# A change to a kernel

A Trainium2 kernel in raw Bass. Each change is traced through the code before it is run; then its result is given, and at the end why.

## The inputs

From the reference program:

~~~python
D_MODEL = 1024
BATCH = 1
SEQ = 256
DEPTH = 2
GRID_W = 64
CTX_LEN = 256
N_MIXERS = 2
HEAD_DIM = 64
NORM_EPS = 1e-6
ATTN_SCALE = HEAD_DIM ** -0.5
A_HEADS = 16
A_KV_HEADS = 4
A_GROUP = A_HEADS // A_KV_HEADS
A_WIDTH = A_HEADS * HEAD_DIM
A_KV_WIDTH = A_KV_HEADS * HEAD_DIM
A_IN = 2 * A_WIDTH + 2 * A_KV_WIDTH
ROPE_THETA = 10000.0
ROPE_AXIS_DIM = HEAD_DIM // 2
ROPE_HALF = ROPE_AXIS_DIM // 2
Q_BLOCK = 128
B_HEADS = 16
B_WIDTH = B_HEADS * HEAD_DIM
B_IN = 4 * B_WIDTH
WIN_R = 8
WIN_C = 16
N_A_LAYERS = (DEPTH + N_MIXERS - 1) // N_MIXERS
N_B_LAYERS = DEPTH // N_MIXERS
N_HEADS = 16
HEAD_DIM_2 = D_MODEL // N_HEADS
MOBA_BLOCK = 256
MOBA_TOPK = 3
N_BUCKETS = 32
MAX_DISTANCE = 128
D_FF = 2816
N_EXPERTS = 8
TOP_K = 2
D_FF_EXPERT = 3584
N_DENSE = (DEPTH + 1) // 2
N_MOE = DEPTH // 2
RMS_EPS = 1e-6
NEG_BIG = -1e30
_drawn_inputs = setup_inputs
def setup_inputs(seed=0):
    out = dict(first_inputs(seed))
    for name, value in second_inputs(seed + 1).items():
        if name != "x":
            out[name + "_2"] = value
    return out
def setup_inputs(seed=0):
    import zlib
    import numpy as np
    out = dict(_drawn_inputs(seed))
    spreads = {}
    factors = {'norm_g': 8.0,
     'a_q_norm_g': 4.456,
     'a_k_norm_g': 8.0,
     'b_rpb': 34.095,
     'final_norm_2': 7.937}
    for name, (base, spread) in spreads.items():
        noise = np.random.default_rng([zlib.crc32(name.encode()), seed]).standard_normal(out[name].shape)
        drawn = base * np.exp(spread * noise) if base else spread * noise
        out[name] = __import__('jax').numpy.asarray(drawn.astype(out[name].dtype))
    for name, factor in factors.items():
        out[name] = (out[name] * factor).astype(out[name].dtype)
    return out
~~~

## The kernel

This version passes the check below. Parts that the changes do not touch are left out, as marked.

~~~python
from contextlib import ExitStack
import numpy as np
import concourse.bass as bass
from concourse import mybir
ALU = mybir.AluOpType
ACT = mybir.ActivationFunctionType
AX = mybir.AxisListType
F32 = mybir.dt.float32
F32R = mybir.dt.float32r
I32 = mybir.dt.int32
U32 = mybir.dt.uint32
P = 128
D = 1024
CH = D // P
TOK = 256
TT = TOK // P
# ... lines 17 to 19 left out
GRID_W = 64
GROWS = TOK // GRID_W
RPB_R, RPB_C = 15, 31
BUCKETS = 32
FF = 2816
EXP, FE = 8, 3584
UW = 2048
NRAW, NSPLIT = 3, 3
# ... lines 28 to 30 left out
EPS = 1e-6
T5W = 384
# ... lines 33 to 39 stand in the diff
VISITS = EXP + MAXOVER
# ... lines 41 to 46 stand in the diff
NEAR_RING = 6
V_NORM, V_BMOD, V_MIX, V_FFN, V_C, V_FINAL = 0, 16, 64, 80, 96, 112
NVEC = 120
def shape_constants():
    f = np.float32
    tok = np.arange(TOK)
# ... lines 53 to 65 left out
    n = np.maximum(TOK - 1 - np.arange(T5W), 0)
    large = 16 + (np.log(np.maximum(n, 1).astype(f) / f(16)) / f(np.log(8.0)) * f(16)).astype(np.int32)
    bucket = np.where(n < 16, n, np.minimum(large, BUCKETS - 1))
    onehot = (bucket[None, :] == np.arange(BUCKETS)[:, None]).astype(f)
# ... lines 70 to 88 stand in the diff
    ff1, ff3, ff2 = A["w1_2"][0], A["w3_2"][0], A["w2_2"][0]
    router = A["router_2"][0]
    units, at, unit_at = [], {}, {}
    def one_unit(name, w, cb, half):
        at.setdefault(name, len(units))
        unit_at[name, cb, half] = len(units)
        rows, cols = slice(half * 512, half * 512 + 512), slice(cb * 512, cb * 512 + 512)
# ... lines 96 to 125 left out
    def columns_by_half(name, w):
        at[name] = len(units)
        for half in range(2):
            for cb in range(2):
                unit_at[name, cb, half] = len(units)
                rows, cols = slice(half * 512, half * 512 + 512), slice(cb * 512, cb * 512 + 512)
# ... lines 132 to 207 left out
    def fill(st, j, part=None):
# ... lines 209 to 217 left out
    def pairs_at(j, part=None):
# ... lines 219 to 245 left out
    with top:
        semaphores = {}
        def sem(name):
            if name not in semaphores:
                semaphores[name] = top.enter_context(nc.semaphore(name))
            return semaphores[name]
        def sb(name, shape, dt=F32, ctx=top):
            return ctx.enter_context(nc.sbuf_tensor(name, shape, dt))
        bank = [top.enter_context(nc.psum_tensor(f"bank{i}", [P, 512], F32)) for i in range(8)]
        xs = sb("xs", [P, 2 * TT, D])
# ... lines 256 to 269 left out
        route = sb("route", [P, R_END])
# ... lines 271 to 317 left out
        lay_2 = ExitStack()
# ... lines 319 to 327 left out
            stick = sb("stick", [P, 4, 512], F32, weights_place)
        hid_s = sb("hid_s", [P, 2, 512], F32, lay_2)
# ... lines 330 to 336 stand in the diff
        act_f = sb("act_f", [P, WIDE, 512])
        xe = sb("xe", [P, CH, SLOTS])
        act_s = sb("act_s", [P, WIDE, 512])
        act_t = sb("act_t", [P, WIDE * FE // 4])
        y_row = sb("y_row", [P, WIDE, D // 4])
        pick = sb("pick", [P, TT, SLOTS])
        pick_g = sb("pick_g", [P, TT, WIDE * P])
        pick_gt = sb("pick_gt", [P, WIDE, TOK])
        current = sb("current", [P, 6])
        visits = sb("visits", [P, VISITS + 1, 6])
# ... lines 347 to 350 left out
        gates = sb("gates", [P, TT, 4])
        hot = sb("hot", [P, TT, 2, EXP])
        facts = sb("facts", [P, 6, EXP])
# ... lines 354 to 356 left out
        rank = sb("rank", [P, EXP])
        rank_tmp = sb("rank_tmp", [P, EXP, EXP])
        key = sb("key", [P, EXP])
        over_from = sb("over_from", [P, OVERS, EXP])
        over = sb("over", [P, OVERS, EXP])
        over_upto = sb("over_upto", [P, OVERS, EXP])
        over_at = sb("over_at", [P, OVERS, EXP])
        base_hot = sb("base_hot", [P, EXP, EXP])
        base_tmp = sb("base_tmp", [P, EXP, 6, EXP])
        over_hot = sb("over_hot", [P, MAXOVER, OVERS * EXP])
        over_of = sb("over_of", [P, MAXOVER, EXP])
        over_base = sb("over_base", [P, MAXOVER])
        over_tmp = sb("over_tmp", [P, MAXOVER, OVERS * EXP])
# ... lines 370 to 384 stand in the diff
            return vec_t[:, V_FFN + CH + c:V_FFN + CH + c + 1]
        def turned_token(t, half):
# ... lines 387 to 417 left out
        def result_bank(t, last=False):
# ... lines 419 to 443 left out
        def raw_unit_before(n):
            before = raw_place(n) - NRAW
# ... lines 446 to 564 left out
        def _(sp):
# ... lines 566 to 574 left out
            def load_near_bias(heads):
                rpb = A["b_rpb"].tensor
                for h in heads:
                    if h >= NEAR_RING:
                        before = h - NEAR_RING
                        sp.wait_ge(sem("b_bias_used"), 4 * (before // 2) + 3 + before % 2)
                    for t in range(TT):
                        for half in range(2):
                            r = 2 * t + 1 - half
                            src = bass.AP(rpb, h * RPB_R * RPB_C + (7 - r) * RPB_C + 15 - (GRID_W - 1),
                                          [[1, GRID_W], [RPB_C, GROWS], [1, GRID_W]])
                            dst = near_bias(h)[half * GRID_W:(half + 1) * GRID_W, t, :]
                            sp.dma_start(dst.rearrange("p (r c) -> p r c", r=GROWS), src)\
                              .then_inc(sem(f"near_landed_{h % NEAR_RING}"), 16)
            def load_t5_bias():
                sp.wait_ge(sem("t5_rows_stored"), 16)
                for h in range(HEADS):
                    for t, c0, n, dst in t5_bias(h):
                        src = bass.AP(scratch.tensor, h * T5W + P * (1 - t), [[1, P], [1, n]])
                        sp.dma_start(dst, src).then_inc(sem("t5_bias_landed"), 16)
            def load_expert_unit(n, e):
                kind, p, c = visit_units[n]
                if kind == 2:
                    q, chunks = hidden_rows[CH * p + c]
                    src = A["e_w2_2"][0, e, q * P:(q + chunks) * P, :]
                    width = chunks * D
                else:
                    first, width = PASSES[p][0], 4 * PASSES[p][1]
                    src = A["e_w1_2" if kind == 1 else "e_w3_2"][0, e, c * P:(c + 1) * P, first:first + width]
                src = src.rearrange("a (c p) n -> p (a c) n", p=P) if len(src.shape) == 3 else src.rearrange("(c p) n -> p c n", p=P)
                dst = ring_slot(n)[:, 0:width].rearrange("p (c n) -> p c n", c=src.shape[1])
# ... lines 606 to 642 left out
            last_visit = sp.value_load(ids[0:1, 15:16], min_val=EXP - 1, max_val=VISITS - 1)
# ... lines 644 to 653 left out
        def _(act):
# ... lines 655 to 658 left out
            rows = [(V_C, A["c"].rearrange("l (c p) -> (l c) p", p=P)),
# ... lines 660 to 760 left out
            def attention_by_two(st):
                plan = plans[st]
                ends, n = group_ends(st), len(plan)
                for j in range(n // 2 + 6):
# ... lines 765 to 783 left out
                    if u in ends:
                        p = ends[u]
                        act.wait_ge(*reached(st, "gated", p + 1))
                        nc.scalar.activation(attended(0, st, p), gated_half(p), ACT.Copy).then_inc(stage_sem["out_hi"], 1)
            def attention_b(evac):
                plan = plans["b"]
                for j in range(B_ROUNDS + 3):
# ... lines 791 to 793 left out
                    for u, i in ((2 * j - 2, 2 * j), (2 * j - 1, 2 * j + 1)):
                        if 0 <= u < len(plan):
# ... lines 796 to 798 left out
                            nc.scalar.activation(prob_t_slot(u), bank[T_BANK["b"][0]][:], ACT.Copy).then_inc(stage_sem["prob_t"], 1)
# ... lines 800 to 806 left out
                    if j % 2 and 0 <= (j - 3) // 2 < PAIRS:
                        p = (j - 3) // 2
                        act.wait_ge(*reached("b", "gated", p + 1))
                        nc.scalar.activation(attended(0, "b", p), gated_half(p), ACT.Copy).then_inc(stage_sem["out_hi"], 1)
            def attention_filled(st, evac):
# ... lines 812 to 817 left out
                for j in range(PAIRS + 3):
# ... lines 819 to 839 left out
                    if 0 <= j - 2 < PAIRS:
                        act.wait_ge(*reached(st, "gated", j - 1))
                        nc.scalar.activation(attended(0, st, j - 2), gated_half(j - 2), ACT.Copy).then_inc(stage_sem["out_hi"], 1)
# ... lines 843 to 877 left out
            def turn_a(cb):
                mods("a_in", cb)
                if 1 <= cb <= 3:
                    for tt in range(4):
                        j = 4 * (cb - 1) + tt
                        act.wait_ge(sem("a_qk_turned"), j + 1)
                        src = bank[4 + j % 3][:].rearrange("p (c t) -> p c t", c=4)
# ... lines 885 to 931 left out
            for j in range(HF):
# ... lines 933 to 939 left out
                nc.scalar.activation(hid_hi[:, j % 2, :], hid_f[:, j % 2, :], ACT.Copy).then_inc(sem("ff_hid_hi"), 1)
# ... lines 941 to 947 left out
            def squares(st, tiles, x_done, scratch):
                for t in range(tiles):
# ... lines 950 to 952 left out
                    nc.scalar.activation(scratch(t), xs[:, t, :], ACT.Square, accum_out=stat[:, t:t + 1]).then_inc(stage_sem["squares"], 1)
            for n, (half, t) in enumerate(((0, 0), (0, 1), (1, 0))):
                act.wait_ge(sem("n5_turned"), n + 1)
                nc.scalar.activation(turned_token(t, half), bank[4 + 2 * t + half][:], ACT.Copy).then_inc(sem("n5_turned_kept"), 1)
# ... lines 957 to 963 left out
            for t in range(TT):
                nc.scalar.activation(xs[:, TT + t, :], xs[:, TT + t, :], ACT.Copy, scale=stat[:, 8 + t:9 + t]).then_inc(sem("n5_h_ready"), 1)
            for b in (0, 2):
                act.wait_ge(sem("first_x_gathered"), b + 1)
                for c in (2 * b, 2 * b + 1):
# ... lines 969 to 975 stand in the diff
                    act.wait_ge(x_used, v * NV + 2 * CH * p + CH)
                    for t in range(groups):
                        ins = nc.scalar.activation(act_s[:, t, 0:width], bank[t][:, 0:width], ACT.Silu)
                    ins.then_inc(sem("act_s_ready"), 1)
                def turned(p):
                    width = PASSES[p][1]
                    act.wait_ge(sem("x_turned"), v * 2 + p + 1)
                    for t in range(groups):
                        ins = nc.scalar.activation(hidden_place(p, t), bank[3 + t][:, 0:width], ACT.Copy)
                    ins.then_inc(sem("act_t_ready"), 1)
                silu(0)
# ... lines 987 to 1015 stand in the diff
            squares("n6", TT, lambda t: (sem("x_added"), 4 * t + 4), lambda t: xs[:, TT + t, :])
            act.wait_ge(sem("y_gained"), 1)
            act.wait_ge(*reached("n6", "root", 1))
            nc.scalar.activation(xs[:, TT, :], xs[:, 0, :], ACT.Copy, scale=stat[:, 8:9]).then_inc(sem("y_done"), 1)
        @block.vector
        def _(dve):
# ... lines 1022 to 1027 left out
            def split(upto):
                while state["split"] < min(upto, NS):
# ... lines 1030 to 1034 left out
                    nc.vector.tensor_tensor(w_lo[:, split_slot(m), :], raw_unit(m),
                                            w_hi[:, split_slot(m), :].bitcast(F32), ALU.subtract).then_inc(lo_ready, 1)
# ... lines 1037 to 1085 left out
            def roots(st, tiles):
                dve.wait_ge(*reached(st, "squares", tiles))
                v, r = stat[:, 4:4 + tiles], stat[:, 8:8 + tiles]
                nc.vector.tensor_scalar(v, stat[:, 0:tiles], 1.0 / D, EPS, ALU.mult, ALU.add).then_inc(stage_sem["mean"], 1)
# ... lines 1090 to 1095 left out
            def late_norm(st):
                for c in range(CH):
                    dve.wait_ge(*reached(st, "h_hi", c + 1))
                    nc.vector.scalar_tensor_tensor(h_lo[:, c, 0:TOK], late_turned(c), late_gain(st, c), h_hi[:, c, 0:TOK].bitcast(F32),
                                                   ALU.mult, ALU.subtract).then_inc(stage_sem["h_lo"], 1)
# ... lines 1101 to 1119 left out
            def norm(st, tiles, scale, shift, read_before, midway=None, early=None):
# ... lines 1121 to 1126 left out
                def rest(c):
# ... lines 1128 to 1130 left out
                    nc.vector.tensor_tensor(h_lo[:, c, 0:width], work[:, c % 2, 0:width],
                                            h_hi[:, c, 0:width].bitcast(F32), ALU.subtract).then_inc(stage_sem["h_lo"], 1)
# ... lines 1133 to 1349 left out
            for cb in range(5):
# ... lines 1351 to 1359 left out
                for tt in range(4):
                    j = 4 * cb + tt
                    sq, qn = prob_t[:, 0, 0:w], work[:, 0, 0:w]
                    src = prob[:, j % 3, 0:w]
                    dst = qk_slot(j)
# ... lines 1365 to 1379 left out
                    kind = 0 if cb < 2 else 1
# ... lines 1381 to 1426 left out
            for t in range(TT):
                nc.vector.tensor_tensor(gained(t), xs[:, t, :], gate_b[:, 1, :], ALU.mult).then_inc(sem("f1_gained"), 1)
# ... lines 1429 to 1439 left out
            for pos in range(2):
                for i in range(4):
                    evacuate_qk("qkv0", pos, i, False)
                if pos == 0:
                    split(at["qkv0"] + 6)
                    dve.wait_ge(sem("f1_gained"), 2)
                    for t in range(TT):
                        nc.vector.tensor_scalar(xs[:, t, :], gained(t), r[:, t:t + 1], None, ALU.mult).then_inc(sem("f1_x_done"), 1)
# ... lines 1448 to 1510 left out
            nc.vector.tensor_scalar(token_id[:, 1:2], token_id[:, 0:1], float(P), None, ALU.add).then_inc(sem("token_id_ready"), 1)
# ... lines 1512 to 1517 left out
            def link(ins):
                then(ins, "dve_step")
            count = route[:, P:P + EXP]
# ... lines 1521 to 1526 left out
            nc.vector.tensor_tensor(xs[:, TT, :], xs[:, 0, :], gate_b[:, 0, :], ALU.mult).then_inc(sem("n5_h_ready"), 1)
            dve.wait_ge(*reached("n5", "squares", TT))
            nc.vector.tensor_scalar(stat[:, 4:4 + TT], stat[:, 0:TT], 1.0 / D, EPS, ALU.mult, ALU.add).then_inc(stage_sem["mean"], 1)
            nc.vector.tensor_tensor(xs[:, TT + 1, :], xs[:, 1, :], gate_b[:, 0, :], ALU.mult).then_inc(sem("n5_h_ready"), 1)
# ... lines 1531 to 1543 left out
            nc.vector.tensor_tensor(facts[:, 2:4, :], hot[:, :, 0, :], hot[:, :, 1, :], ALU.add).then_inc(sem("chosen"), 1)
            nc.vector.tensor_tensor(gates[:, :, 0], best[:, :, 1], best[:, :, 0], ALU.subtract).then_inc(sem("chosen"), 1)
# ... lines 1546 to 1550 left out
            slot_number = route[:, P:P + SLOTS]
# ... lines 1552 to 1562 left out
            by_rank = lambda ap: ap.unsqueeze(1).broadcast_to([P, EXP, EXP])
            by_over = lambda ap: ap.unsqueeze(1).broadcast_to([P, OVERS, EXP])
            by_extra = lambda ap: ap.unsqueeze(1).broadcast_to([P, MAXOVER, OVERS * EXP])
            link(nc.vector.tensor_copy(amount[:], bank[7][:, 448:448 + EXP]))
# ... lines 1567 to 1573 stand in the diff
            link(nc.vector.tensor_tensor(over_at[:], over_upto[:], over[:], ALU.subtract))
# ... lines 1575 to 1583 stand in the diff
            nc.vector.tensor_copy(ids[:], ids_f[:]).then_inc(sem("routed"), 1)
            link(nc.vector.tensor_tensor(over_tmp[:], over_hot[:], by_extra(flat(over_from[:])), ALU.mult))
            link(nc.vector.tensor_reduce(over_base[:], over_tmp[:], AX.X, ALU.add))
            link(nc.vector.tensor_reduce(over_of[:], over_hot[:].rearrange("p i (k e) -> p i e k", k=OVERS), AX.X, ALU.add))
# ... lines 1588 to 1590 left out
            link(nc.vector.tensor_reduce(visits[:, 0:EXP, :], base_tmp[:], AX.X, ALU.add))
            link(nc.vector.tensor_tensor(base_tmp[:, 0:MAXOVER], over_of[:].unsqueeze(2).broadcast_to([P, MAXOVER, 6, EXP]),
                                         facts[:].unsqueeze(1).broadcast_to([P, MAXOVER, 6, EXP]), ALU.mult))
# ... lines 1594 to 1614 stand in the diff
                dve.wait_ge(sem("current_ready"), v)
                for t in range(TT):
                    ins = nc.vector.tensor_scalar(pick[:, t, :], slot_number, current[:, t:t + 1], current[:, 2 + t:3 + t],
                                                  ALU.is_equal, ALU.mult)
                ins.then_inc(sem("pick_ready"), 1)
            def visit(v, groups, last):
                def gated(p):
                    width = PASSES[p][1]
                    dve.wait_ge(x_used, v * NV + 2 * CH * (p + 1))
                    dve.wait_ge(sem("act_s_ready"), v * 2 + p + 1)
# ... lines 1625 to 1646 stand in the diff
                gated(1)
                if not last:
                    dve.wait_ge(sem("x_gathered"), v * 2 + 2)
# ... lines 1650 to 1656 stand in the diff
                    for b in range(4):
# ... lines 1658 to 1668 stand in the diff
            dve.wait_ge(sem("last_gain_landed"), 16)
            def gain_row(t):
                dve.wait_ge(*reached("n6", "squares", t + 1))
                nc.vector.tensor_tensor(xs[:, t, :], xs[:, t, :], gate_b[:, 1, :], ALU.mult).then_inc(sem("y_gained"), 1)
            gain_row(0)
            dve.wait_ge(*reached("n6", "squares", TT))
            nc.vector.tensor_scalar(stat[:, 4:4 + TT], stat[:, 0:TT], 1.0 / D, EPS, ALU.mult, ALU.add).then_inc(stage_sem["mean"], 1)
# ... lines 1676 to 1678 left out
            nc.vector.tensor_scalar(xs[:, TT + 1, :], xs[:, 1, :], stat[:, 9:10], None, ALU.mult).then_inc(sem("y_done"), 1)
        @block.gpsimd
        def _(pool):
# ... lines 1682 to 1693 left out
            for w in range(2):
                pool.dma_start(gate_b[:, w, :], bass.AP(A["b_mod"].tensor, 2 * D, [[0, P], [1, D]])).then_inc(sem("gate_bias_landed"), 16)
            pool.wait_ge(sem("a_x_done"), 8)
            pool.dma_start(gate_b[:, 0, :], bass.AP(A["b_mod"].tensor, 5 * D, [[0, P], [1, D]])).then_inc(sem("gate_bias_1_landed"), 16)
# ... lines 1698 to 1701 left out
            for h in range(HEADS):
                pool.wait_ge(sem(f"near_landed_{h % NEAR_RING}"), 64 * (h // NEAR_RING + 1))
                b = near_bias(h).rearrange("p t (r c) -> p t r c", c=GRID_W)
                nc.gpsimd.tensor_tensor(b, b, near.unsqueeze(1).unsqueeze(1).broadcast_to([P, TT, GROWS, GRID_W]), ALU.add)\
# ... lines 1706 to 1717 stand in the diff
            pool.dma_start(gate_b[:, 0, :], bass.AP(A["ffn_norm_2"].tensor, D, [[0, P], [1, D]])).then_inc(sem("ffn_gain_landed"), 16)
            pool.dma_start(gate_b[:, 1, :], bass.AP(A["final_norm_2"].tensor, 0, [[0, P], [1, D]])).then_inc(sem("last_gain_landed"), 16)
            pool.dma_start(route[:], A["route"]).then_inc(sem("route_landed"), 16)
            pool.dma_start(router_w[:], router.rearrange("(c p) e -> p c e", p=P)).then_inc(sem("route_landed"), 16)
            root("n5", TT)
            def step(ins):
# ... lines 1724 to 1730 stand in the diff
            step(nc.gpsimd.tensor_tensor(gates[:, :, 2], gates[:, :, 2], minus_one[:, 0:TT], ALU.pow))
            step(nc.gpsimd.tensor_tensor(gates[:, :, 3], gates[:, :, 1], gates[:, :, 2], ALU.mult))
# ... lines 1733 to 1735 left out
            step(nc.gpsimd.tensor_tensor(hot_gate[:], hot[:, :, 1, :], gate_of(3), ALU.mult))
            nc.gpsimd.tensor_tensor(facts[:, 4:6, :], facts[:, 4:6, :], hot_gate[:], ALU.add).then_inc(sem("gates_ready"), 1)
            pool.wait_ge(sem("n5_h_ready"), 2 * TT)
# ... lines 1739 to 1774 stand in the diff
            def three(out_, a_hi, a_lo, b_hi, b_lo, start, stop):
                nc.tensor.matmul(out_, a_hi, b_hi, start=start, stop=False)
# ... lines 1777 to 1889 left out
            def out_pair(st, p, cb):
# ... lines 1891 to 1900 left out
                for t in range(TT):
                    tok = slice(t * P, (t + 1) * P)
# ... lines 1903 to 2061 left out
            rows = lambda n: [("rows", t) for t in range(n)]
# ... lines 2063 to 2121 left out
            def ff_out(j):
# ... lines 2123 to 2126 left out
                for half in range(2):
                    for t in range(TT):
                        for c in range(2):
                            tok = slice(c * TOK + t * P, c * TOK + (t + 1) * P)
# ... lines 2131 to 2180 left out
            before, every = route[:, 0:P], ones[:, 0:P]
            nc.tensor.matmul(bank[1][:, 0:TT * EXP], before, facts[:, 2:4, :].rearrange("p t e -> p (t e)"), start=True, stop=False)
            nc.tensor.matmul(bank[1][:, EXP:TT * EXP], every, facts[:, 2, :], start=False, stop=True).then_inc(sem("slots"), 1)
            amounts = bank[7][:, 448:448 + EXP]
            nc.tensor.matmul(amounts, every, facts[:, 2, :], start=True, stop=False)
            nc.tensor.matmul(amounts, every, facts[:, 3, :], start=False, stop=True).then_inc(sem("slots"), 1)
# ... lines 2187 to 2195 left out
            def visit(v, groups, last):
                def next_tokens():
                    pe.wait_ge(sem("pick_ready"), v + 2)
                    for t in range(TT):
                        ins = nc.tensor.matmul(bank[7][0:SLOTS, TOK:TOK + 1], pick[:, t, :], token_id[:, t:t + 1], start=t == 0, stop=t == TT - 1)
# ... lines 2201 to 2207 stand in the diff
                            ins = nc.tensor.transpose(bank[b][:, c * SLOTS:(c + 1) * SLOTS], slot_row[0:SLOTS, k * P:(k + 1) * P],
# ... lines 2209 to 2215 stand in the diff
                            ins = nc.tensor.transpose(bank[t][:, tok * P:(tok + 1) * P], pick_g[:, tok, t * P:(t + 1) * P], eye)
                    ins.then_inc(sem("pick_turned"), 1)
                def turn(p):
                    pe.wait_ge(sem("act_f_ready"), v * 2 + p + 1)
                    for t in range(groups):
# ... lines 2221 to 2234 stand in the diff
                    if (kind, p, c) == (1, 0, 0):
                        pe.wait_ge(sem("xe_ready_act"), v + 1)
                        pe.wait_ge(sem("xe_ready_dve"), v + 1)
                    if (kind, p, c) == (1, 1, 0):
                        pe.wait_ge(sem("act_s_ready"), v * 2 + 1)
                    if (kind, p, c) == (3, 1, 0):
# ... lines 2241 to 2247 stand in the diff
                    pe.wait_ge(x_landed[n % RING], v * (16 * NV // RING) + 16 * (n // RING + 1 + (n % RING < NFIRST)))
                    w = ring_slot(n)
                    if kind == 2:
# ... lines 2251 to 2256 left out
                    else:
                        width = PASSES[p][1]
                        for t in range(groups):
                            for g in range(4):
                                ins = nc.tensor.matmul(bank[t if kind == 1 else 3 + t][g * TILE:(g + 1) * TILE, 0:width],
                                                       xe[:, c, t * TILE:(t + 1) * TILE], w[:, g * width:(g + 1) * width],
                                                       start=c == 0, stop=c == CH - 1)
# ... lines 2264 to 2270 stand in the diff
                        if tok == 0 and t:
                            pe.wait_ge(sem("last_y_ready_dve"), t)
                        for b in range(4):
                            part = slice(b * TILE, (b + 1) * TILE)
                            ins = nc.tensor.matmul(bank[4 * tok + b][:, 0:TOK], pick_gt[part, t, tok * P:(tok + 1) * P], y_row[part, t, :],
# ... lines 2276 to 2286 stand in the diff
INPUTS = ["x", "c", "ctx", "c_ctx", "norm_g", "w_mod", "b_mod", "a_w_in", "a_q_norm_g", "a_k_norm_g", "a_w_out", "b_w_in",
          "b_rpb", "b_w_out", "final_norm_g", "w_qkv_2", "w_o_2", "mixer_norm_2", "ffn_norm_2", "rel_bias_2", "w1_2", "w3_2",
          "w2_2", "router_2", "e_w1_2", "e_w3_2", "e_w2_2", "final_norm_2"]
def kernel(**inputs):
# ... lines 2291 to 2295 left out
    A = {k: nc.dram_tensor("in_" + k, a.shape, mybir.dt.from_np(a.dtype), kind="ExternalInput").ap() for k, a in arrays.items()}
# ... lines 2297 to 2300 left out
~~~

## The check

Each version is built for the chip and then run in the instruction-level simulator with its race detector on. The run must end, and the outputs must be finite and agree with the reference within bounds. A version can fail by a data race, a semaphore race, a deadlock, NaN or inf, wrong values, a read of memory that it has not written, or a refusal by the build. The simulator fills memory that was never written with NaN and refuses most reads of bytes that still belong to an earlier tile. The race detector takes semaphore waits and drains, with what follows from them, as order. Queue order serves between TensorE's matmuls and transposes, except in the row-tile case below; on another engine it does not order a compute instruction's write after an earlier compute instruction's read, whatever the distance. It also counts as data races, when nothing orders them, two engines on one PSUM bank and 32-partition quadrant, reads included; two matmuls from different row tiles of one tiling mode into one bank and quadrant; and two Pool instructions in which different Q7 cores both read or both write the same 16 partitions, the cores being counted from each operand's start partition. A wait on an engine's compute instruction covers its earlier compute instructions. Most reads of SBUF or PSUM bytes last written under another tensor's name are refused, padding included.

## Change 1, to the kernel above

~~~diff
--- before.py
+++ after.py
@@ -33,7 +33,9 @@
 HF = FF // 256
 TILE = 32
 WIDE, NARROW = 3, 2
-FIRST_NARROW = 4
+RANK_AT = [0, 4, 1, 2, 3, 5, 6, 7]
+FIRST_VISITS = [WIDE, NARROW, WIDE, WIDE, WIDE, NARROW]
+WIDE_RANKS = 4
 SLOTS = WIDE * TILE
 MORE = NARROW * TILE
 MAXOVER = 6
@@ -41,6 +43,7 @@
 OVERS = 3
 PASSES = [(0, 512), (4 * 512, 384)]
 RING = 16
+COMBINE_BANKS = [3, 4, 5, 7]
 QKV_ORDER = [0, 2, 4, 1, 3, 5]
 B_ORDER = [0, 1, 2, 3, 6, 7, 4, 5]
 BLOCK_ORDER = {"b_in": B_ORDER, "qkv0": QKV_ORDER, "qkv1": QKV_ORDER}
@@ -70,19 +73,19 @@
     e = np.arange(EXP)
     tie = np.where(e == 0, 1e5, EXP - 1 - e)
     thresholds = np.repeat(SLOTS + MORE * np.arange(OVERS), EXP)
-    row = np.concatenate([np.arange(P), tie, thresholds, np.tile(e, OVERS)])[None, :]
+    row = np.concatenate([np.arange(P), tie, thresholds, np.tile(e, OVERS), RANK_AT])[None, :]
     route = np.concatenate([(q < k).astype(f), np.broadcast_to(row, (P, row.shape[1])).astype(f)], 1)
     spread = (np.arange(P)[:, None] % 32 == np.arange(4)[None, :]).astype(f)
     return keep, once, onehot, np.ascontiguousarray(route), np.ascontiguousarray(spread)
 R_TIE = 2 * P
 R_FROM = R_TIE + EXP
 R_EXPERT = R_FROM + OVERS * EXP
-R_END = R_EXPERT + OVERS * EXP
+R_RANK = R_EXPERT + OVERS * EXP
+R_END = R_RANK + EXP
 K_ID, K_NEAR, K_STRICT, K_NEGS, K_END = 0, 128, 192, 320, 448
 def build(nc, A, out):
     scratch = nc.dram_tensor("t5_rows", [HEADS, T5W], F32, kind="Internal").ap()
     token_rows = nc.dram_tensor("token_rows", [TOK, D], F32, kind="Internal").ap()
-    result_rows = nc.dram_tensor("result_rows", [VISITS, SLOTS, D], F32, kind="Internal").ap()
     a_w_in, a_w_out = A["a_w_in"][0], A["a_w_out"][0]
     b_w_in, b_w_out = A["b_w_in"][0], A["b_w_out"][0]
     w_mod, w_qkv, w_o = A["w_mod"], A["w_qkv_2"], A["w_o_2"]
@@ -330,7 +333,6 @@
         hid_f = sb("hid_f", [P, 2, 512], F32, lay_2)
         hid_hi = sb("hid_hi", [P, 2, 512], F32R, lay_2)
         hid_lo = sb("hid_lo", [P, 2, 512], F32R, lay_2)
-        none = sb("none", [P, TOK], F32, lay_2)
         lay_2.close()
         ahead.close()
         ring_h = sb("ring_h", [P, 4, UW])
@@ -370,15 +372,9 @@
         ids_f = sb("ids_f", [P, 16])
         ids = sb("ids", [P, 16], I32)
         slot_token = sb("slot_token", [P, 8], U32)
-        place = sb("place", [P, TT, EXP])
-        place_step = sb("place_step", [P, OVERS, EXP])
-        place_tmp = sb("place_tmp", [P, TT, EXP])
-        place_pair = sb("place_pair", [P, TT, 2, EXP])
-        place_f = sb("place_f", [P, TT, 2])
-        place_row = sb("place_row", [P, TT, 2], U32)
         token_id = diag[:, 0, 0:TT]
         slot_row = xs[:, TT, :]
-        sb("gap_before_ring_t", [P, 1526])
+        sb("gap_before_ring_t", [P, 1526 + 92])
         ring_t = sb("ring_t", [P, 3, UW])
         FIRST_BANKS = (6, 7, 2, 5)
         def expert_gain(c):
@@ -969,7 +965,6 @@
                     last = nc.scalar.activation(xe[:, c, :], bank[FIRST_BANKS[b]][:, c % 2 * SLOTS:(c % 2 + 1) * SLOTS], ACT.Copy,
                                                 scale=expert_gain(c))
             last.then_inc(sem("xe_ready_act"), 1)
-            act.nop().then_inc(sem("y_taken"), 1)
             def visit(v, groups, last):
                 def silu(p):
                     width = PASSES[p][1]
@@ -987,29 +982,26 @@
                 turned(0)
                 silu(1)
                 turned(1)
-                if last:
-                    act.wait_ge(sem("pick_turned"), 1)
-                    for t in range(groups):
-                        ins = nc.scalar.activation(pick_gt[:, t, :], bank[t][:, 0:TOK], ACT.Copy)
-                    ins.then_inc(sem("pick_gt_ready"), 1)
-                else:
+                act.wait_ge(sem("pick_turned"), v + 1)
+                for t in range(groups):
+                    ins = nc.scalar.activation(pick_gt[:, t, :], bank[t][:, 0:TOK], ACT.Copy)
+                ins.then_inc(sem("pick_gt_ready"), 1)
+                if not last:
                     act.wait_ge(sem("x_gathered"), v * 2 + 1)
                     nc.scalar.activation(xe[:, 0:4, :].rearrange("p c s -> p (c s)"), bank[0][:, 0:4 * SLOTS], ACT.Copy)\
                       .then_inc(sem("xe_ready_act"), 1)
                 act.wait_ge(x_used, v * NV + NV)
                 if last:
-                    act.wait_ge(sem("row_buffer_free"), v + 1)
                     nc.scalar.activation(y_row[:, 0, :], result_bank(0, True), ACT.Copy).then_inc(sem("last_y_ready_act"), 1)
                 else:
-                    act.wait_ge(sem("row_buffer_free"), v + 1)
                     for t in range(groups):
                         ins = nc.scalar.activation(y_row[:, t, :], result_bank(t), ACT.Copy)
-                    ins.then_inc(sem("y_taken"), 1)
-            with act.Fori(0, FIRST_NARROW) as v:
-                visit(v, WIDE, False)
+                    ins.then_inc(sem("y_ready"), 1)
+            for v, groups in enumerate(FIRST_VISITS):
+                visit(v, groups, False)
             act.wait_ge(sem("routed"), 1)
             last_visit = act.value_load(ids[0:1, 15:16], min_val=EXP - 1, max_val=VISITS - 1)
-            with act.Fori(FIRST_NARROW, last_visit) as v:
+            with act.Fori(len(FIRST_VISITS), last_visit) as v:
                 visit(v, NARROW, False)
             with act.Fori(last_visit, last_visit + 1) as v:
                 visit(v, NARROW, True)
@@ -1567,7 +1559,7 @@
             link(nc.vector.scalar_tensor_tensor(key[:], amount[:], float(EXP), route[:, R_TIE:R_TIE + EXP], ALU.mult, ALU.add))
             link(nc.vector.tensor_tensor(rank_tmp[:], by_rank(key[:]), key[:].unsqueeze(2).broadcast_to([P, EXP, EXP]), ALU.is_gt))
             link(nc.vector.tensor_reduce(rank[:], rank_tmp[:], AX.X, ALU.add))
-            link(nc.vector.tensor_scalar(key[:], rank[:], float(FIRST_NARROW) - 0.5, float(MORE - SLOTS), ALU.is_gt, ALU.mult))
+            link(nc.vector.tensor_scalar(key[:], rank[:], float(WIDE_RANKS) - 0.5, float(MORE - SLOTS), ALU.is_gt, ALU.mult))
             link(nc.vector.tensor_tensor(over_from[:], by_over(key[:]), route[:, R_FROM:R_EXPERT].rearrange("p (k e) -> p k e", k=OVERS), ALU.add))
             link(nc.vector.tensor_tensor(over[:], by_over(amount[:]), over_from[:], ALU.is_gt))
             link(nc.vector.tensor_tensor_scan(flat(over_upto[:]), ones[:, 0:OVERS * EXP], flat(over[:]), 0.0, ALU.mult, ALU.add))
@@ -1575,9 +1567,10 @@
             link(nc.vector.tensor_tensor(over_hot[:], by_extra(flat(over_at[:])), count[:, 0:MAXOVER].unsqueeze(2).broadcast_to([P, MAXOVER, OVERS * EXP]),
                                          ALU.is_equal))
             link(nc.vector.tensor_tensor(over_hot[:], over_hot[:], by_extra(flat(over[:])), ALU.mult))
-            link(nc.vector.tensor_tensor(over_tmp[:], over_hot[:], by_extra(route[:, R_EXPERT:R_END]), ALU.mult))
+            link(nc.vector.tensor_tensor(over_tmp[:], over_hot[:], by_extra(route[:, R_EXPERT:R_RANK]), ALU.mult))
             link(nc.vector.tensor_reduce(ids_f[:, EXP:VISITS], over_tmp[:], AX.X, ALU.add))
-            link(nc.vector.tensor_tensor(base_hot[:], by_rank(rank[:]), count.unsqueeze(2).broadcast_to([P, EXP, EXP]), ALU.is_equal))
+            link(nc.vector.tensor_tensor(base_hot[:], by_rank(rank[:]), route[:, R_RANK:R_END].unsqueeze(2).broadcast_to([P, EXP, EXP]),
+                                         ALU.is_equal))
             link(nc.vector.tensor_tensor(rank_tmp[:], base_hot[:], by_rank(count), ALU.mult))
             link(nc.vector.tensor_reduce(ids_f[:, 0:EXP], rank_tmp[:], AX.X, ALU.add))
             link(nc.vector.tensor_scalar(ids_f[:, 15:16], over_upto[:, OVERS - 1, EXP - 1:EXP], float(EXP - 1), None, ALU.add))
@@ -1594,21 +1587,6 @@
             link(nc.vector.tensor_reduce(visits[:, EXP:VISITS, :], base_tmp[:, 0:MAXOVER], AX.X, ALU.add))
             link(nc.vector.tensor_tensor(visits[:, EXP:VISITS, 0:TT], visits[:, EXP:VISITS, 0:TT],
                                          over_base[:].unsqueeze(2).broadcast_to([P, MAXOVER, TT]), ALU.subtract))
-            def places():
-                by_token = lambda ap: ap.unsqueeze(1).broadcast_to([P, TT, EXP])
-                link(nc.vector.tensor_scalar(place_step[:], over_at[:], float(EXP), float(SLOTS), ALU.add, ALU.mult))
-                link(nc.vector.tensor_tensor(over[:], place_step[:], over_from[:], ALU.subtract))
-                link(nc.vector.tensor_scalar(key[:], rank[:], float(SLOTS), None, ALU.mult))
-                link(nc.vector.tensor_tensor(place_step[:, 1:OVERS], over[:, 1:OVERS], over[:, 0:OVERS - 1], ALU.subtract))
-                link(nc.vector.tensor_tensor(place_step[:, 0], over[:, 0], key[:], ALU.subtract))
-                link(nc.vector.tensor_tensor(place[:], facts[:, 0:TT, :], by_token(key[:]), ALU.add))
-                for k in range(OVERS):
-                    link(nc.vector.tensor_tensor(place_tmp[:], facts[:, 0:TT, :], by_token(over_from[:, k]), ALU.is_ge))
-                    link(nc.vector.tensor_tensor(place_tmp[:], place_tmp[:], by_token(place_step[:, k]), ALU.mult))
-                    link(nc.vector.tensor_tensor(place[:], place[:], place_tmp[:], ALU.add))
-                link(nc.vector.tensor_tensor(place_pair[:], hot[:], place[:].unsqueeze(2).broadcast_to([P, TT, 2, EXP]), ALU.mult))
-                link(nc.vector.tensor_reduce(place_f[:], place_pair[:], AX.X, ALU.add))
-                nc.vector.tensor_copy(place_row[:], place_f[:]).then_inc(sem("place_ready"), 1)
             def picks(v):
                 nc.vector.tensor_scalar(current[:], visits[:, bass.ds(v, 1), :].rearrange("p a q -> p (a q)"), 0.0, None, ALU.add)\
                   .then_inc(sem("current_ready"), 1)
@@ -1625,22 +1603,22 @@
                     for t in range(groups):
                         ins = nc.vector.tensor_tensor(act_f[:, t, 0:width], act_s[:, t, 0:width], bank[3 + t][:, 0:width], ALU.mult)
                     ins.then_inc(sem("act_f_ready"), 1)
-                if last:
-                    places()
+                if not isinstance(v, int) or v:
+                    dve.wait_ge(sem("y_combined"), v)
+                    for b in range(4):
+                        x = xs[:, 0:TT, b * TOK:(b + 1) * TOK]
+                        y = bank[COMBINE_BANKS[b]][:, 0:TT * TOK].rearrange("p (t n) -> p t n", t=TT)
+                        nc.vector.tensor_tensor(x, x, y, ALU.add).then_inc(sem("y_added"), 1)
                 gated(0)
-                if last:
-                    for t in range(TT):
-                        dst = pick_g[:, t, 0:groups * P].rearrange("p (a b s) -> p a b s", a=groups, b=4)
-                        src = pick[:, t, 0:groups * TILE].rearrange("p (a s) -> p a s", a=groups).unsqueeze(2)
-                        ins = nc.vector.tensor_scalar(dst, src.broadcast_to([P, groups, 4, TILE]), current[:, 4 + t:5 + t], None, ALU.mult)
-                    ins.then_inc(sem("pick_g_ready"), 1)
-                    for t in range(TT):
-                        dve.wait_ge(sem("rows_back"), 32 * (t + 1))
-                        for choice in range(2):
-                            nc.vector.scalar_tensor_tensor(xs[:, t, :], xs[:, TT + choice, :], gates[:, t, 2 + choice:3 + choice], xs[:, t, :],
-                                                           ALU.mult, ALU.add).then_inc(sem("row_added"), 1)
-                            dve.wait_ge(sem("row_added"), 2 * t + choice + 1)
-                else:
+                now = current if not isinstance(v, int) or v else visits[:, 0, :]
+                for t in range(TT):
+                    dst = pick_g[:, t, 0:groups * P].rearrange("p (a b s) -> p a b s", a=groups, b=4)
+                    src = slot_number[:, 0:groups * TILE].rearrange("p (a s) -> p a s", a=groups).unsqueeze(2)
+                    ins = nc.vector.tensor_scalar(dst, src.broadcast_to([P, groups, 4, TILE]), now[:, t:t + 1], now[:, 4 + t:5 + t],
+                                                  ALU.is_equal, ALU.mult)
+                ins.then_inc(sem("pick_g_ready"), 1)
+                if not last:
+                    dve.wait_ge(sem("pick_g_ready"), v + 1)
                     picks(v + 1)
                     dve.wait_ge(sem("slot_token_summed"), v + 1)
                     nc.vector.tensor_copy(slot_token[0:SLOTS, 0:1], bank[7][0:SLOTS, TOK:TOK + 1]).then_inc(sem("slot_token_ready"), 1)
@@ -1650,7 +1628,6 @@
                     nc.vector.tensor_copy(xe[:, 4:8, :].rearrange("p c s -> p (c s)"), bank[1][:, 0:4 * SLOTS]).then_inc(sem("xe_ready_dve"), 1)
                     return
                 dve.wait_ge(x_used, v * NV + NV)
-                dve.wait_ge(sem("row_buffer_free"), v + 1)
                 for t in range(1, groups):
                     nc.vector.tensor_copy(y_row[:, t, :], result_bank(t, True)).then_inc(sem("last_y_ready_dve"), 1)
                 for t in range(TT):
@@ -1658,11 +1635,11 @@
                         dve.wait_ge(sem("x_combined"), 4 * t + b + 1)
                         x = xs[:, t, b * TOK:(b + 1) * TOK]
                         nc.vector.tensor_tensor(x, x, bank[4 * t + b][:, 0:TOK], ALU.add).then_inc(sem("x_added"), 1)
-            with dve.Fori(0, FIRST_NARROW) as v:
-                visit(v, WIDE, False)
+            for v, groups in enumerate(FIRST_VISITS):
+                visit(v, groups, False)
             dve.wait_ge(sem("routed"), 1)
             last_visit = dve.value_load(ids[0:1, 15:16], min_val=EXP - 1, max_val=VISITS - 1)
-            with dve.Fori(FIRST_NARROW, last_visit) as v:
+            with dve.Fori(len(FIRST_VISITS), last_visit) as v:
                 visit(v, NARROW, False)
             with dve.Fori(last_visit, last_visit + 1) as v:
                 visit(v, NARROW, True)
@@ -1706,12 +1683,6 @@
                   .then_inc(sem("b_bias_ready"), 1)
             root("f1", TT)
             root("n2", TT)
-            nc.gpsimd.memset(none[:], 0.0).then_inc(sem("pool_step"), 1)
-            pool.wait_ge(sem("pool_step"), 1)
-            for v in range(FIRST_NARROW, VISITS):
-                pool.dma_start(result_rows[v].rearrange("p (a n) -> p a n", a=4), none[0:SLOTS, :].unsqueeze(1).broadcast_to([SLOTS, 4, TOK]))\
-                    .then_inc(sem("no_rows_stored"), 16)
-            pool.wait_ge(sem("no_rows_stored"), 16 * (VISITS - FIRST_NARROW))
             root("n3", TT)
             root("n4", TT)
             pool.wait_ge(sem("f1_x_done"), 2)
@@ -1724,7 +1695,7 @@
                 ins.then_inc(sem("pool_step"), 1)
                 gate_steps[0] += 1
                 pool.wait_ge(sem("pool_step"), gate_steps[0])
-            gate_steps = [1]
+            gate_steps = [0]
             pool.wait_ge(sem("gap_exp"), 1)
             step(nc.gpsimd.memset(minus_one[:], -1.0))
             step(nc.gpsimd.tensor_scalar(gates[:, :, 2], gates[:, :, 1], 1.0, None, ALU.add))
@@ -1739,36 +1710,18 @@
             for t in range(TT):
                 pool.dma_start(token_rows[t * P:(t + 1) * P, :], xs[:, TT + t, :]).then_inc(sem("token_rows_stored"), 16)
             pool.wait_ge(sem("token_rows_stored"), 16 * TT)
-            pool.nop().then_inc(sem("row_buffer_free"), 1)
             def visit(v, groups):
+                rows = groups * TILE
                 pool.wait_ge(sem("slot_token_ready"), v + 1)
                 pool.nop().then_inc(sem("pool_step"), 1)
-                pool.indirect_dma_start(slot_row[0:SLOTS, :], None, token_rows, bass.IndirectOffsetOnAxis(ap=slot_token[0:SLOTS, 0:1], axis=0))\
+                pool.indirect_dma_start(slot_row[0:rows, :], None, token_rows, bass.IndirectOffsetOnAxis(ap=slot_token[0:rows, 0:1], axis=0))\
                     .then_inc(sem("slot_row_landed"), 16)
-                pool.wait_ge(sem("y_taken"), v + 2)
-                pool.nop().then_inc(sem("pool_step"), 1)
-                for b in range(4):
-                    dst = result_rows[bass.ds(v, 1), 0:groups * TILE, b * TOK:(b + 1) * TOK].rearrange("a (t s) n -> s (a t) n", s=TILE)
-                    pool.dma_start(dst, y_row[b * TILE:(b + 1) * TILE, 0:groups, :]).then_inc(sem("result_rows_stored"), 16)
-                pool.wait_ge(sem("result_rows_stored"), v * 64 + 64)
-                pool.nop().then_inc(sem("row_buffer_free"), 1)
-            with pool.Fori(0, FIRST_NARROW) as v:
-                visit(v, WIDE)
+            for v in range(len(FIRST_VISITS)):
+                visit(v, (FIRST_VISITS + [NARROW])[v + 1])
             pool.wait_ge(sem("routed"), 1)
             last_visit = pool.value_load(ids[0:1, 15:16], min_val=EXP - 1, max_val=VISITS - 1)
-            with pool.Fori(FIRST_NARROW, last_visit) as v:
+            with pool.Fori(len(FIRST_VISITS), last_visit) as v:
                 visit(v, NARROW)
-            pool.wait_ge(sem("place_ready"), 1)
-            pool.wait_ge(sem("x_gathered"), last_visit * 2)
-            all_rows = result_rows.rearrange("v p d -> (v p) d")
-            for t in range(TT):
-                if t:
-                    pool.wait_ge(sem("row_added"), 2 * t)
-                for choice in range(2):
-                    pool.nop().then_inc(sem("pool_step"), 1)
-                    pool.indirect_dma_start(xs[:, TT + choice, :], None, all_rows,
-                                            bass.IndirectOffsetOnAxis(ap=place_row[:, t, choice:choice + 1], axis=0))\
-                        .then_inc(sem("rows_back"), 16)
             root("n6", TT)
         @block.tensor
         def _(pe):
@@ -2201,7 +2154,7 @@
                     ins.then_inc(sem("slot_token_summed"), 1)
                 def turn_rows():
                     pe.wait_ge(sem("slot_row_landed"), v * 16 + 16)
-                    pe.wait_ge(sem("act_s_ready"), v * 2 + 2)
+                    pe.wait_ge(sem("pick_gt_ready"), v + 1)
                     for b in range(2):
                         for c in range(4):
                             k = 4 * b + c
@@ -2209,7 +2162,7 @@
                                                       eye[0:SLOTS, 0:SLOTS])
                         ins.then_inc(sem("x_gathered"), 1)
                 def turn_picks():
-                    pe.wait_ge(sem("pick_g_ready"), 1)
+                    pe.wait_ge(sem("pick_g_ready"), v + 1)
                     pe.wait_ge(sem("act_s_ready"), v * 2 + 2)
                     for t in range(groups):
                         for tok in range(TT):
@@ -2221,14 +2174,28 @@
                         for k in range(PASSES[p][1] // P):
                             ins = nc.tensor.transpose(bank[3 + t][:, k * P:(k + 1) * P], act_f[:, t, k * P:(k + 1) * P], eye)
                     ins.then_inc(sem("x_turned"), 1)
+                def combine(before):
+                    pe.wait_ge(sem("y_ready"), v)
+                    for tok in range(TT):
+                        for t in range(before):
+                            for b in range(4):
+                                part = slice(b * TILE, (b + 1) * TILE)
+                                ins = nc.tensor.matmul(bank[COMBINE_BANKS[b]][:, tok * TOK:(tok + 1) * TOK],
+                                                       pick_gt[part, t, tok * P:(tok + 1) * P], y_row[part, t, :],
+                                                       start=tok == 0 and t == 0, stop=tok == TT - 1 and t == before - 1)
+                    ins.then_inc(sem("y_combined"), 1)
                 for n, (kind, p, c) in enumerate(visit_units):
+                    if n == 2 and (not isinstance(v, int) or v):
+                        combine((FIRST_VISITS + [NARROW])[v - 1] if isinstance(v, int) else NARROW)
+                    if n == CH and (not isinstance(v, int) or v):
+                        pe.wait_ge(sem("y_added"), v * 4)
                     if n == 2 * CH + 3:
                         turn(0)
                     if n == 2 * CH + 5 and not last:
                         next_tokens()
                     if n == 4 * CH + 3:
                         turn(1)
-                    if n == 4 * CH + 5 and last:
+                    if n == 4 * CH + 5:
                         turn_picks()
                     if n == 5 * CH + 2 and not last:
                         turn_rows()
@@ -2241,7 +2208,6 @@
                         pe.wait_ge(sem("act_t_ready"), v * 2 + 1)
                     if kind == 2 and c == 0:
                         if p == 0:
-                            pe.wait_ge(sem("y_taken"), v + 1)
                             if not last:
                                 pe.wait_ge(sem("slot_token_ready"), v + 1)
                         pe.wait_ge(sem("act_t_ready"), v * 2 + p + 1)
@@ -2264,7 +2230,7 @@
                     ins.then_inc(x_used, 1)
                 if not last:
                     return
-                pe.wait_ge(sem("pick_gt_ready"), 1)
+                pe.wait_ge(sem("pick_gt_ready"), v + 1)
                 pe.wait_ge(sem("last_y_ready_act"), 1)
                 for tok in range(TT):
                     for t in range(groups):
@@ -2276,11 +2242,11 @@
                                                    start=t == 0, stop=t == groups - 1)
                             if t == groups - 1:
                                 ins.then_inc(sem("x_combined"), 1)
-            with pe.Fori(0, FIRST_NARROW) as v:
-                visit(v, WIDE, False)
+            for v, groups in enumerate(FIRST_VISITS):
+                visit(v, groups, False)
             pe.wait_ge(sem("routed"), 1)
             last_visit = pe.value_load(ids[0:1, 15:16], min_val=EXP - 1, max_val=VISITS - 1)
-            with pe.Fori(FIRST_NARROW, last_visit) as v:
+            with pe.Fori(len(FIRST_VISITS), last_visit) as v:
                 visit(v, NARROW, False)
             with pe.Fori(last_visit, last_visit + 1) as v:
                 visit(v, NARROW, True)
~~~

### Trace

1. Hunks in order.
- Constants: `FIRST_NARROW` becomes `RANK_AT`, `FIRST_VISITS` and `WIDE_RANKS`; `COMBINE_BANKS = [3, 4, 5, 7]`.
- `route` gains eight columns, `R_RANK:R_END`. DRAM `result_rows` goes.
- SBUF: `none` and the six `place*` tensors go; `gap_before_ring_t` grows by 92 floats.
- ACT: the `y_taken` nop goes; `pick_gt` is filled every visit; `y_row` no longer waits for `row_buffer_free`; new `y_ready`.
- DVE: threshold name, `over_tmp` slice and `base_hot` source change; `places()` goes; `y_added` adds into `xs[:, 0:TT]`; `pick_g` every visit from `slot_number` and `now`.
- Pool: zero stores, result stores and final gathers go; `gate_steps = [0]`; gather of `rows` rows.
- PE: `turn_rows` waits for `pick_gt_ready`; `turn_picks` every visit; `combine` at n == 2; `y_added` wait at n == CH; `y_taken` wait goes.
- Four engines unroll six visits, then Fori from 6.

2. Route layout. The row part is 128 + 8 + 24 + 24 + 8 = 192 columns, 320 with the first 128. `R_TIE` = 256, `R_FROM` = 264, `R_EXPERT` = 288, `R_RANK` = 312, `R_END` = 320. The `over_tmp` operand `route[:, R_EXPERT:R_RANK]` keeps 24 columns. Closed.

3. Does the visit order match the widths? `base_hot[i, e]` is `rank[e] == RANK_AT[i]`. Visits 0..7 take ranks 0, 4, 1, 2, 3, 5, 6, 7; widths are W N W W W N, then narrow. Ranks 0..3 get threshold 96 and ranks 4..7 get 64 through `float(WIDE_RANKS) - 0.5`. These agree. The tie of 1e5 still puts expert 0 at rank 0, and visit 0 takes rank 0. `last_visit` is at least 7, so Fori(6, last_visit) runs at least once, and the last visit is narrow.

4. Space. Growth is `route` +32 bytes. The removed `place*` tensors hold 64 + 96 + 64 + 128 + 16 + 16 bytes; padded to 32 each they free 416. The gap goes from 6104 (6112 padded) to 6472 (6496 padded), +384. So 32 + 384 - 416 = 0, and `ring_t` stays where it was if slots pad to 32 bytes. Tensors between `route` and the gap move by 32 bytes; `none`, 1 KiB, leaves `lay_2`. Whether a left-out layer now reaches a ring that is loaded early cannot be told from printed lines.

5. Pool semaphore. The removed memset was the one `pool_step` increment that `gate_steps = [1]` counted. Starting at 0, the first `step` raises to 1 and waits for 1. The visit nops come later. Closed.

6. `combine`, v = 1: `before` = FIRST_VISITS[0] = 3. v = 2: 2. v = 5: FIRST_VISITS[4] = 3. v = 6 in the Fori: NARROW, and FIRST_VISITS[5] is NARROW. Correct.
Layout: `pick_g` repeats each group's 32 slots four times, so `pick_gt[part, t, ...]` has slots on each quadrant. `y_row` quadrant b holds output columns b*256 onward, and the DVE add takes `b * TOK`. Correct.

7. PSUM flags in `combine`. `start` is true only at tok 0, t 0. The Trainium skill (PSUM) says this clears the whole 2 KiB bank's bits in the quadrants written, so columns 256..511 are overwritten at tok 1, t 0 and added to afterwards. Each b is one row tile with its own bank, so two row tiles never share one. Closed.

8. Who still uses banks 3, 4, 5, 7 at n == 2? `pe.wait_ge(sem("y_ready"), v)` follows ACT's `turned(1)` and its result copies of visit v-1. DVE's `gated(1)` read of banks 3.. precedes `act_f_ready`, on which `turn(1)` waited. DVE's token read of bank 7 column 256 is `slot_token_ready`, waited before kind 2. Units 0 and 1 have open groups in banks 0..2 only. After `combine`, kind 3 starts at n == 8 behind `y_added >= 4*v`; `next_tokens` and the results come later. Bank 7 therefore closes.

9. Does removing the `y_taken` wait before kind 2 expose the result banks? For v >= 1, the `y_ready` wait at n == 2 is earlier and at least as strong. At v = 0 the `xe_ready_act` and `xe_ready_dve` waits cover the first-gather banks.

10. `y_row` and `pick_gt` rewrites. ACT writes `y_row` after `x_used >= v*NV + NV`, which is past the combine of v-1 at n == 2. It writes `pick_gt` after `pick_turned >= v+1`, from unit 4*CH+5, also past it. In the last visit DVE writes `y_row[:, 1]` over ACT's older data: ordered through `y_ready`, PE and `x_used`. Closed.

11. Banks 0..2. `turn_picks` waits for `act_s_ready >= 2v+2`, so `silu(1)` has read them; at width 3 it uses bank 2 too. `turn_rows` writes banks 0 and 1 after `pick_gt_ready >= v+1`. Could the results of a wide visit lie in bank 2? `result_bank` is left out; the `slot_token_ready` wait before kind 2 points to bank 7, and this cannot be settled further.

12. `xs[:, 0:TT]` across visits. The adds of visit 1 and visit 2 are both DVE. Between them PE waits for `y_added >= 4` at n == 8 of visit 1, then combines, and DVE waits for `y_combined >= 2`. That chain orders read after write. The final adds follow `x_combined`, also after the PE wait. ACT's `n5` squares were awaited by DVE.

13. `pick_g`. At v = 0 `now` is `visits[:, 0, :]`; all six columns of `current` are first filled through `picks(1)`, and `current_ready` counts to v, so this is consistent. `picks(v+1)` rewrites `current` after `pick_g_ready >= v+1`. The rewrite of `pick_g` at v follows `y_combined >= v`, past PE's `turn_picks` of v-1. The two pointer scalars are both fp32, and the output keeps its old shape. The gate in `now[4+t]` is zero for unchosen tokens, so dropping `current[2+t]` is harmless. Whether visit 0's gate columns wait for `gates_ready` rests on left-out lines near the `visits` reduction, which forms all six columns.

14. Short gather. At v = 0, rows = 64, yet `turn_rows` transposes `slot_row[0:SLOTS]`, 96 rows. Are rows 64..95 unwritten? `slot_row` is `xs[:, TT, :]`, filled by the n5 scaling under the same name, and Pool waited for `n5_h_ready` before the gather. They are finite, and visit 1 uses `xe` columns 0..63 only. Visit 2 gathers 96. Rewriting waits for `slot_token_ready`, behind DVE's `x_gathered` wait of the previous visit. Closed.

15. Deadlock. DVE at v waits for `y_combined`; PE gets there on `y_ready`, which ACT gives after the last unit of v-1. PE at n == 8 needs only the adds. `gated(0)` needs 16 units; `turn(0)` at n == 19 needs `gated(0)`; `next_tokens` at 21 needs `picks(v+1)`, after `pick_g`; `turn_picks` at 37 needs `pick_g`. Nothing points backward.

16. Tail. Pool's removed waits on `place_ready` and `rows_back` have no remaining consumer. The `n6` scratch over `xs[:, TT]` is ordered after `turn_rows` through `x_combined` and `x_added`.

17. Weighing: every new handoff closes. The riskiest is `combine` into banks 3, 4, 5 and 7, closed by `pe.wait_ge(sem("y_ready"), v)` before it and `pe.wait_ge(sem("y_added"), v * 4)` after. The left-out layout and `result_bank` carry the remaining risk. The forecast is a pass.

Verdict before the run: it passes the check (chance of passing: 82 in 100).

### Result

The version passed the check. It also gave the right result on a Trainium2 chip.

## Why change 1 passed

A near version failed with a data race:

~~~text
RaceCondition: Single-core race (core 0)
WRITE(current) without proper synchronization with prior op READ(current) which is DVE instruction #1008, but this WRITE is only synchronized with DVE instructions through #1005.
Prior Instruction I-4839 : DVE TensorScalarPtr out=[dt.float32@pick_g_set:[[768, 128], [1, 256]]] in=[dt.float32@route_set+128:[[320, 128], [32, 2], [0, 4], [1, 32]], dt.float32@current_set:[[6, 128], [1, 1]], dt.float32@current_set+4:[[6, 128], [1, 1]]] op0=AluOpType.is_equal reverse0=False op1=AluOpType.mult reverse1=False apply_transpose=False is_tensor_scalar_addr=False is_scalar_tensor_tensor=False is_tensor_tensor_scan=False negate_second_output=False 
[cut]
~~~

From that version to this one:

~~~diff
--- before.py
+++ after.py
@@ -34,6 +34,6 @@
 TILE = 32
 WIDE, NARROW = 3, 2
-RANK_AT = [0, 4, 1, 5, 2, 3, 6, 7]
-FIRST_VISITS = [WIDE, NARROW, WIDE, NARROW, WIDE, WIDE]
+RANK_AT = [0, 4, 1, 2, 3, 5, 6, 7]
+FIRST_VISITS = [WIDE, NARROW, WIDE, WIDE, WIDE, NARROW]
 WIDE_RANKS = 4
 SLOTS = WIDE * TILE
@@ -1605,6 +1605,6 @@
                     ins.then_inc(sem("act_f_ready"), 1)
                 if not isinstance(v, int) or v:
+                    dve.wait_ge(sem("y_combined"), v)
                     for b in range(4):
-                        dve.wait_ge(sem("y_combined"), v * 4 - 3 + b)
                         x = xs[:, 0:TT, b * TOK:(b + 1) * TOK]
                         y = bank[COMBINE_BANKS[b]][:, 0:TT * TOK].rearrange("p (t n) -> p t n", t=TT)
@@ -1619,4 +1619,5 @@
                 ins.then_inc(sem("pick_g_ready"), 1)
                 if not last:
+                    dve.wait_ge(sem("pick_g_ready"), v + 1)
                     picks(v + 1)
                     dve.wait_ge(sem("slot_token_summed"), v + 1)
@@ -2183,6 +2184,5 @@
                                                        pick_gt[part, t, tok * P:(tok + 1) * P], y_row[part, t, :],
                                                        start=tok == 0 and t == 0, stop=tok == TT - 1 and t == before - 1)
-                                if tok == TT - 1 and t == before - 1:
-                                    ins.then_inc(sem("y_combined"), 1)
+                    ins.then_inc(sem("y_combined"), 1)
                 for n, (kind, p, c) in enumerate(visit_units):
                     if n == 2 and (not isinstance(v, int) or v):
~~~

The easiest place to break was `current`. Every visit after 0 now reads it in the `pick_g` instructions (`now[:, t:t + 1]` and `now[:, 4 + t:5 + t]`), and `picks(v + 1)` overwrites it soon after on the same engine.

The line that keeps this right is `dve.wait_ge(sem("pick_g_ready"), v + 1)`. `pick_g_ready` is raised once per visit by the last `pick_g` instruction, so the wait covers both reads.

The near version lacks that line. Its message names exactly this pair: WRITE(current) against READ(current) by DVE #1008, whose output is `pick_g_set` and whose scalars are `current_set` and `current_set+4`. Synchronisation reached only #1005. The deciding rule comes from the check as stated: outside TensorE, queue order does not order a compute instruction's write after an earlier compute instruction's read.

The kernel before the change read `current` into `pick_g` only in the last visit, which runs no `picks`. Its `pick` reads in `picks` were covered by the wait on `slot_token_summed`, behind PE's wait on `pick_ready`.

The other differing lines, the visit order and the `y_combined` counting, do not touch this pair.

The trace in hindsight. Step 13 decided it: "`picks(v+1)` rewrites `current` after `pick_g_ready >= v+1`". The closing step named `combine` as the riskiest access, but the near version failed at `current`.

One detail of step 16 is false: it calls `rows_back` a removed wait of Pool's. Pool raised `rows_back` and DVE waited on it; Pool's removed waits there were on `place_ready`, `x_gathered` and `row_added`. The slip does not affect the verdict, since `rows_back`, `place_ready` and `row_added` are gone on both sides.

The pass settles the doubts left in step 4 (layout), step 11 (`result_bank`) and step 13 (gate columns at visit 0) for this version. Those three rested on left-out lines; step 15's unit order also rests on `visit_units`, which is not printed.

To carry over. When a change adds a per-visit read of a small DVE operand that a later DVE instruction overwrites, check for a semaphore wait covering the new read; waits that covered the older reads may come only after the overwrite.
